# A change to a kernel

A Trainium2 kernel in raw Bass. Each change is traced through the code before it is run; then its result is given, and at the end why.

## The inputs

From the reference program:

~~~python
D_MODEL = 1024
BATCH = 1
SEQ = 256
DEPTH = 2
GRID_W = 64
CTX_LEN = 256
N_EVEN = (DEPTH + 1) // 2
N_ODD = DEPTH // 2
N_MOD = 6
NORM_EPS = 1e-6
ROPE_BASE = 10000.0
Q_BLOCK = 128
NEG_INF = -1e30
A_GROUPS = 4
A_GROUP_DIM = 128
A_WIDTH = A_GROUPS * A_GROUP_DIM
CHUNK = 128
B_HEADS = 4
B_HEAD_DIM = 64
B_WIDTH = B_HEADS * 2 * B_HEAD_DIM
EVEN_IN = 2 * A_WIDTH + 3 * B_WIDTH
C_HEADS = 8
C_HEAD_DIM = 64
C_WIDTH = C_HEADS * C_HEAD_DIM
WIN_H = 8
WIN_W = 16
D_HEADS = 4
D_NOPE = 64
D_ROPE = 32
D_VDIM = 128
Q_LORA = 256
KV_LORA = 128
D_WIDTH = D_HEADS * D_VDIM
ODD_IN = 3 * C_WIDTH + Q_LORA + KV_LORA + D_ROPE
MIX_WIDTH = A_WIDTH + B_WIDTH
D_FF = 2816
N_EXPERTS = 8
TOP_K = 2
D_FF_EXPERT = 3584
kernel_name = 'hybrid_diffusion_trunk'
~~~

The reference program's inputs, by name, type and shape:

~~~text
x: float32 [1, 256, 1024]
c: float32 [1, 1024]
ctx: float32 [1, 256, 1024]
c_ctx: float32 [1024]
w_mod: float32 [2, 1024, 6144]
b_mod: float32 [2, 6144]
norm_g: float32 [2, 4, 1024]
ev_w_in: float32 [1, 1024, 2560]
ev_w_out: float32 [1, 1024, 1024]
sgu_w: float32 [1, 4, 128, 128]
sgu_b: float32 [1, 4, 128]
sgu_g: float32 [1, 512]
diff_lq1: float32 [1, 64]
diff_lk1: float32 [1, 64]
diff_lq2: float32 [1, 64]
diff_lk2: float32 [1, 64]
diff_subln_g: float32 [1, 128]
ffn_w1: float32 [1, 1024, 2816]
ffn_w3: float32 [1, 1024, 2816]
ffn_w2: float32 [1, 2816, 1024]
od_w_in: float32 [1, 1024, 1952]
od_w_out: float32 [1, 1024, 1024]
na_rpb: float32 [1, 8, 15, 31]
mla_gq: float32 [1, 256]
mla_w_uq: float32 [1, 256, 384]
mla_gkv: float32 [1, 128]
mla_w_ukv: float32 [1, 128, 768]
router_w: float32 [1, 1024, 8]
moe_w1: float32 [1, 8, 1024, 3584]
moe_w3: float32 [1, 8, 1024, 3584]
moe_w2: float32 [1, 8, 3584, 1024]
~~~

## The kernel

This version passes the check below. Parts that the changes do not touch are left out, as marked.

~~~python
import math
import numpy as np
import concourse.bass as bass
from concourse import mybir
from contextlib import ExitStack
F32 = mybir.dt.float32
F32R = mybir.dt.float32r
I32 = mybir.dt.int32
U32 = mybir.dt.uint32
ALU = mybir.AluOpType
ACT = mybir.ActivationFunctionType
AX = mybir.AxisListType.X
P = 128
D = 1024
KT = D // P
CTX = 256
TOK = 512
SEQ = 256
# ... lines 19 to 29 left out
NE = 8
FFE = 3584
JE = FFE // 512
UNIT = 2048
NRAW = 6
NSPLIT = 2
NSP_E = 3
CAP = 128
# ... lines 38 to 78 left out
def weight_units(w):
# ... lines 80 to 83 left out
    units = mods(0, 1) + mods(4, 5)
    for s in range(10):
        units.append(("split", "ev", cols(w["ev_w_in"][0], 256 * s)))
# ... lines 87 to 89 left out
        if s == 2:
            units.append(("direct", "sgu", [(0, (4, P), w["sgu_w"][0].rearrange("g p q -> p g q"))]))
        if s >= 6:
            units += mods(2 * s - 4, 2 * s - 2)
    for s in range(4):
        units.append(("split", "evo", cols(w["ev_w_out"][0], 256 * s)))
# ... lines 96 to 103 left out
    units += [("split", "down", [(0, (2, D), down[:, 2 * s:2 * s + 2, :])]) for s in range(FT // 2)]
    units += mods(32, 36)
    od = w["od_w_in"][0]
    for s in OD_ORDER:
        units.append(("split", "od", cols(od, min(256 * s, OD_IN - 256))))
        if s == 1:
            units += mods(36, 40)
        if s == 2:
            units.append(("latent", "latent", [(0, (2, 384), w["mla_w_uq"][0].rearrange("(k p) n -> p k n", p=P)),
                                               (768, (768,), w["mla_w_ukv"][0])]))
# ... lines 114 to 120 stand in the diff
    order = [("a", 0), ("b", 0)]
    for j in range(1, JE):
        order += [("a", j), ("b", j), ("d", j - 1)]
    return order + [("d", JE - 1)]
ORDER = expert_order()
NU = 2 * len(ORDER)
NORM_USES = {"tmp": ("n1", "n2", "n3", "n4", "n5", "n6"), "h": ("n2", "n4", "n6"),
# ... lines 128 to 133 stand in the diff
    ctx = ExitStack()
    with ctx:
        def sb(name, shape, dt=F32):
            return ctx.enter_context(nc.sbuf_tensor(name, shape, dt))
        sems = {}
        def nsem(name, kind, v):
            return S("norm_" + kind), KT * NORM_USES[kind].index(name) + v
        def S(name):
            if name not in sems:
                sems[name] = ctx.enter_context(nc.semaphore(name))
            return sems[name]
        RAW = sb("raw_weights", [P, NRAW, UNIT])
        SPH = sb("split_high", [P, NSPLIT, UNIT], F32R)
        SPL = sb("split_low", [P, NSPLIT, UNIT], F32R)
        X = sb("residual", [P, KT, TOK])
# ... lines 149 to 162 stand in the diff
        BM = sb("b_mod_cols", [P, 96])
        VC = sb("vector_cols", [P, V_ALL])
        SC = sb("silu_c", [P, KT, 32])
        MROW = sb("mod_row_buffers", [P, 2, 512])
# ... lines 167 to 172 stand in the diff
        def ov(a, n, *shape):
            v = OV[:, a:a + n]
            if len(shape) == 2:
                return v.rearrange("p (a b) -> p a b", a=shape[0])
            return v
# ... lines 178 to 192 left out
        HFULL = Y[:, :, 256:512]
        YACC = [Y[:, 2 * i:2 * i + 2, 0:256] for i in range(4)]
        HTH = HH[:, 0:4, :].rearrange("p (t f) n -> p t (f n)", t=2)
        HTL = HL[:, 0:4, :].rearrange("p (t f) n -> p t (f n)", t=2)
        GROW, GE, SIL = [X[:, 2 * c:2 * c + 2, 0:256] for c in range(2)], X[:, 4:6, 0:256], X[:, 6:8, 0:256]
        GDIAG = X[:, 4:8, 0:256].rearrange("p a (b n) -> p a b n", b=2)
        RT = TAB[:, 0, :]
# ... lines 200 to 202 left out
        need, count = [], [0] * NRAW
        release, ns, nd = [], 0, 0
        split_at, direct_at, mod_at = [], [], []
        of = {}
# ... lines 207 to 231 left out
        def raw_of(r):
            return RAW[:, r % NRAW, :]
        def esplit(u):
            g = u % NSP_E
            if g < NSPLIT:
                return SPH[:, g, :], SPL[:, g, :]
            return (HH[:, 4:8, :].rearrange("p a b -> p (a b)"), HL[:, 4:8, :].rearrange("p a b -> p (a b)"))
# ... lines 239 to 262 left out
        N = {
            "n1": norm("n1", KT, ys(0), TOK, D, ("y_evac0", lambda t: t + 1)),
            "n2": norm("n2", KT, xs(0), TOK, D, ("norm_res", lambda t: nsem("n1", "res", t + 1)[1]), bank=4),
            "n3": norm("n3", KT, ys(0), TOK, D, ("ffn_evac", lambda t: t + 1), bank=0),
            "n4": norm("n4", KT, xs(0), TOK, D, ("norm_res", lambda t: nsem("n3", "res", t + 1)[1])),
            "n5": norm("n5", KT, ys(256), SEQ, D, ("y_evac1", lambda t: t + 1), bank=3),
            "n6": norm("n6", KT, xs(256), SEQ, D, ("norm_res", lambda t: nsem("n5", "res", t + 1)[1])),
# ... lines 270 to 317 left out
        def link(dve, ins):
            own_steps[0] += 1
            ins.then_inc(S("vector_step"), 1)
            dve.wait_ge(S("vector_step"), own_steps[0])
        def dve_rstd(dve, n):
            dve.wait_ge(*norm_root(n["name"]))
            dve.reciprocal(n["root"], n["root"]).then_inc(S("norm_recip"), 1)
# ... lines 325 to 345 left out
        def act_modulate(act, n, l, which, c0, full=False):
            a, sh = mod_vectors(l, which)
            nt, wd = n["nt"], n["width"]
            for t in range(nt):
# ... lines 350 to 357 left out
                if not full:
                    act.wait_ge(*nsem(n["name"], "h", t + 1))
                    act.activation(HH[:, t, c0:TOK], HF[:, t % 2, :wd], ACT.Copy).then_inc(S("norm_hh"), 1)
# ... lines 361 to 389 left out
        def act_split(act, s, j):
            r = split_at[s]
            if j == 0:
                act.wait_ge(S(f"raw{r % NRAW}"), need[r])
# ... lines 394 to 415 left out
        def unit_used(s):
            if s in of["down"]:
                d = of["down"].index(s)
                return S("gk_used"), 2 * d + (9 if d == FT // 2 - 1 else 2)
            return S("bank_full"), full_after[s]
# ... lines 421 to 458 left out
        def pe_mod_rows(pe, i, bank):
            r = mod_at[i]
            pe.wait_ge(S(f"raw{r % NRAW}"), need[r])
# ... lines 462 to 516 left out
        def act_mods(act, g0, g1, rows):
            for g in range(g0, g1):
# ... lines 519 to 521 left out
                act.activation(MROW[:, g % 2, :], PS[rows][:, :], ACT.Copy).then_inc(S("mod_rows"), 1)
        def dve_mods(dve, v0, v1, bank):
            l, m0, c0, n = v0 // 6, 8 * (v0 % 6), 16 * (v0 % 6), v1 - v0
            dve.wait_ge(S("mod_turned"), 2 * v1)
            dve.tensor_tensor(MOD[:, l, m0:m0 + 8 * n, :],
                              PS[bank][:, c0:c0 + 16 * n].rearrange("p (m v) -> p m v", v=2),
                              BM[:, 48 * l + m0:48 * l + m0 + 8 * n].rearrange("p (m o) -> p m o", o=1)
                              .to_broadcast([P, 8 * n, 2]), ALU.add).then_inc(S("mod_evac"), n)
            dve.wait_ge(S("mod_evac"), v1)
        def dve_first_pair(dve, g):
# ... lines 532 to 540 left out
            dve.scalar_tensor_tensor(VEC[:, 0, 0, 2 * g:2 * g + 2, :], MOD[:, 0, 8 + 2 * g:10 + 2 * g, :], 1.0, gain,
                                     ALU.add, ALU.mult).then_inc(S("first_affine"), 1)
        def act_first_tiles(act, g):
# ... lines 544 to 555 left out
            act.activation(HH[:, t, :], HF[:, 0, :], ACT.Copy).then_inc(S("norm_hh"), 1)
            act.wait_ge(S("first_odd"), g + 1)
            act.activation(HH[:, t + 1, :], HF[:, 1, :], ACT.Copy).then_inc(S("norm_hh"), 1)
# ... lines 559 to 606 left out
        def pe_attention(pe, a, units, between=lambda i: None):
# ... lines 608 to 640 left out
        def act_attention(act, a, units, between=lambda i: None):
            for i in range(len(units) + 3):
# ... lines 643 to 664 left out
                if i >= 4 and i % 2 == 0 and a == 1:
# ... lines 666 to 668 left out
                    act.activation(HH[dst], src, ACT.Copy).then_inc(S("o_high"), 1)
        def dve_attention(dve, a, units, between=lambda i: None):
            lag = 3 + a
            for i in range(len(units) + lag):
                between(i)
                if i < len(units):
# ... lines 675 to 681 left out
                    if u["bias"]:
                        dve.wait_ge(S("bias_ready"), i + 1)
                        local = PS[2 * (i % 2)][:, CTX:]
                        dve.tensor_tensor(local, local, BT[:, i % 2, :], ALU.add).then_inc(S("biased"), 1)
# ... lines 686 to 690 left out
                if 1 <= i <= len(units):
# ... lines 692 to 697 left out
                    if nm == 2:
                        link(dve, dve.tensor_scalar(PB[:, b + 1, :n], PB[:, b + 1, :n], SM[:, c + 5:c + 6],
                                                    SM[:, 1:2], ALU.mult, ALU.mult))
                        dve.scalar_tensor_tensor(PB[:, b, :n], PB[:, b, :n], SM[:, c + 4:c + 5], PB[:, b + 1, :n],
                                                 ALU.mult, ALU.add).then_inc(S(f"prob{a}"), 1)
# ... lines 703 to 722 left out
        def dve_sgu(dve, g):
# ... lines 724 to 733 left out
            dve.tensor_tensor(U[:, g, :], t1, U[:, g, :], ALU.mult).then_inc(S("sgu_out"), 1)
# ... lines 735 to 739 left out
        def pe_rope(pe, l, ready, tiles=range(8)):
            for i in tiles:
# ... lines 742 to 745 left out
                pe.matmul(PS[4 + i % 2][0:x.shape[0], :SEQ], r, x, start=True, stop=True).then_inc(S(f"rot{l}"), 1)
        def dve_rope(dve, l, tiles=range(8)):
            for i in tiles:
# ... lines 749 to 754 left out
                dve.tensor_tensor(t1, PS[4 + i % 2][0:n, :SEQ], s, ALU.mult).then_inc(S(f"rot_sin{l}"), 1)
                link(dve, dve.tensor_tensor(t2, x, c, ALU.mult))
                dve.wait_ge(S(f"rot_sin{l}"), i + 1)
                dve.tensor_tensor(x, t1, t2, ALU.add).then_inc(S(f"roped{l}"), 1)
# ... lines 759 to 763 left out
        def dve_key_rope(dve):
# ... lines 765 to 768 left out
            dve.tensor_tensor(KROT, t1, t2, ALU.add).then_inc(S("key_roped"), 1)
# ... lines 770 to 776 left out
        def _(sp):
# ... lines 778 to 782 left out
            sp.dma_start(OV[V_C:V_C + 8, P:2 * P], w["c_ctx"].rearrange("(m p) -> m p", p=P)).then_inc(S("rows_in"), 16)
# ... lines 784 to 787 left out
            sp.dma_start(OV[V_GKV:V_GKV + 1, P:2 * P], w["mla_gkv"]).then_inc(S("rows_in"), 16)
            sp.dma_start(OV[V_SUB:V_SUB + 1, P:2 * P], w["diff_subln_g"]).then_inc(S("rows_in"), 16)
# ... lines 790 to 794 left out
            def load(r):
                for off, shape, src in UNITS[r][2]:
# ... lines 797 to 800 left out
                    sp.dma_start(dst, src).then_inc(S(f"raw{r % NRAW}"), 16)
            def expert_load(b, e, u):
# ... lines 803 to 811 left out
                sp.dma_start(dst, src).then_inc(S(f"eraw{u % NRAW}"), 16)
            def experts(b):
                g0 = b * NE * NU
                for u in range(NRAW):
                    if b == 0:
                        sem, v = release[len(UNITS) - NRAW + (u - len(UNITS)) % NRAW]
                        sp.wait_ge(S(sem), v)
                    else:
                        sp.wait_ge(S("e_low"), g0 - NRAW + u + 1)
# ... lines 821 to 826 left out
                for u in range(NU - NRAW):
                    sp.wait_ge(S("e_low"), g0 + (NE - 1) * NU + u + 1)
                    expert_load(b, NE - 1, u + NRAW)
# ... lines 830 to 841 left out
            for r in range(len(UNITS)):
                if r == split_at[of["odo"][2]]:
                    load_bias()
                if r >= NRAW:
                    sem, v = release[r - NRAW]
# ... lines 847 to 849 left out
            sp.wait_ge(S("flag_ready"), 1)
            more = sp.value_load(SM[0:1, 60:61].bitcast(I32))
# ... lines 852 to 859 left out
        def _(pool):
            for i, k in enumerate(("diff_lq1", "diff_lk1", "diff_lq2", "diff_lk2")):
                pool.dma_start(OV[:, 256 + 64 * i:320 + 64 * i], bass.AP(w[k].tensor, 0, [[0, P], [1, 64]]))\
                    .then_inc(S("lambda_in"), 16)
# ... lines 864 to 869 stand in the diff
                mask = CON[:, C_MASK:C_MASK + GRID].rearrange("p (o n) -> p o n", o=1).to_broadcast([P, 4, GRID])
                neg = CON[:, C_NEG:C_NEG + GRID].rearrange("p (o n) -> p o n", o=1).to_broadcast([P, 4, GRID])
                pool.tensor_tensor(b, b, mask, ALU.mult).then_inc(S("masked"), 1)
                pool.wait_ge(S("masked"), i + 1)
                pool.tensor_tensor(b, b, neg, ALU.add).then_inc(S("bias_ready"), 1)
        @block.scalar
        def _(act):
            act.wait_ge(S("consts_in"), 16)
            act.activation(IDR[:, :], ident, ACT.Copy).then_inc(S("ident_r"), 1)
# ... lines 879 to 884 left out
            act.activation(SM[:, 4:6], SM[:, 2:4], ACT.Exp).then_inc(S("lam_exp"), 1)
            act.wait_ge(S("eps"), 1)
            act_table(act, ACT.Sqrt, 47)
            for t in range(TT):
                act.wait_ge(S(f"tokens_in{t // 2}"), 16)
                act.activation(SQUARED0[t], TOKENS[t], ACT.Square, accum_out=SM[:, 8 + t:9 + t])\
                   .then_inc(S("token_sums"), 1)
            act.wait_ge(S("token_sums"), TT)
            act.activation(SM[:, 12:16], SM[:, 8:12], ACT.Sqrt, bias=SM[:, 0:1], scale=1.0 / D)\
               .then_inc(S("token_root"), 1)
            for f in range(1, KT, 2):
                act.wait_ge(S("x_full"), f + 1)
                act.activation(X[:, f, :], PS[f % 4][:, :], ACT.Copy).then_inc(S("x_odd"), 1)
# ... lines 898 to 901 left out
            for g, s in run("ev"):
# ... lines 903 to 922 left out
                if s == 4:
                    act.wait_ge(S("sgu_var"), 1)
                    act.activation(SM[:, 36:40], SM[:, 28:32], ACT.Sqrt, bias=SM[:, 0:1]).then_inc(S("sgu_std"), 1)
            act.wait_ge(*unit_used(of["ev"][-1]))
            for g in range(4):
                act.wait_ge(S("sgu_out"), g + 1)
                act.activation(HH[:, g, :], U[:, g, :], ACT.Copy).then_inc(S("sgu_high"), 1)
# ... lines 930 to 938 left out
            for h in range(4):
                act_mods(act, 8 + h, 9 + h, 5)
                act.wait_ge(S("sub_out"), h + 1)
                act.activation(HH[:, 4 + h, :], OUN[:, h, :], ACT.Copy).then_inc(S("sub_high"), 1)
            for g, s in run("evo"):
                to(g + 1)
                for j in range(2):
                    act.wait_ge(*bank_full(g, j))
                    act.activation(Y[:, 2 * s + j, :], PS[j][:, :], ACT.Copy).then_inc(S("y_evac0"), 1)
# ... lines 948 to 966 left out
            for k in range(FT):
                act.wait_ge(S("g_done"), k + 1)
                if k == 0:
                    act.wait_ge(*unit_used(of["up"][-1]))
                if k >= 4:
                    act.wait_ge(S("gk_used"), k - 3)
                act.activation(HH[:, k % 4, :], G[:, k, :], ACT.Copy).then_inc(S("gk_high"), 1)
# ... lines 974 to 977 left out
            def act_latent(i0, i1):
                for i in range(i0, i1):
                    act.wait_ge(S("mla_full"), i + 1)
                    b = PS[2 + i % 2]
                    if i < 4:
                        act.activation(QD[0:96, i, :], b[0:96, :SEQ], ACT.Copy, scale=SCALE_D).then_inc(S("mla_evac"), 1)
                    elif i < 8:
                        act.activation(KD[0:64, i - 4, :], b[0:64, :], ACT.Copy).then_inc(S("mla_evac"), 1)
                    else:
                        act.activation(VD[:, i - 8, :], b[:, :], ACT.Copy).then_inc(S("mla_evac"), 1)
            for g, p, s in run_od():
# ... lines 989 to 998 left out
                for j in range(2):
# ... lines 1000 to 1004 left out
                    elif s < 4:
                        act.activation(KC[:, 2 * (s - 2) + j, :], b[:, :], ACT.Copy).then_inc(S("od_evac"), 1)
                    elif s < 6:
                        dst = VCT[:, 2 * j:2 * j + 2, 256 * (s - 4):256 * (s - 3)]
                        act.activation(dst, b[:, :].rearrange("p (t n) -> p t n", t=2), ACT.Copy)\
                           .then_inc(S("od_evac"), 1)
                    elif s == 6:
                        act.activation(CQ[:, j, :], b[:, :SEQ], ACT.Copy).then_inc(S("od_evac"), 1)
                    elif j == 0:
                        act.activation(CKV, b[:, :], ACT.Copy).then_inc(S("od_evac"), 1)
                    else:
                        act.activation(KD[64:96, 0, :], b[96:128, :], ACT.Copy).then_inc(S("od_evac"), 1)
                    to(min(g + 2, of["od"][-1]), j)
# ... lines 1018 to 1021 left out
            act.wait_ge(*unit_used(of["odo"][0] - 1))
# ... lines 1023 to 1027 left out
            for g, s in run("odo"):
                to(g + 1)
                for j in range(2):
                    act.wait_ge(*bank_full(g, j))
                    act.activation(Y[:, 2 * s + j, 256:512], PS[j][:, :SEQ], ACT.Copy).then_inc(S("y_evac1"), 1)
                    to(g + 2, j)
                for j in range(2):
                    act_square(act, N["n5"], 2 * s + j)
            act_root(act, N["n5"])
            act_mods(act, 22, 24, 5)
# ... lines 1038 to 1058 stand in the diff
                def xe_high(e, r):
                    act.wait_ge(S("xe_full"), 2 * (NE * b + e) + r + 1)
                    act.activation(XEH[:, 2 * r:2 * r + 2, :, :],
                                   PS[XBANK[r]][:, :].rearrange("p (f e n) -> p f e n", f=2, e=2),
                                   ACT.Copy).then_inc(S("xe_high"), 1)
                def gt_high(e, j):
                    act.wait_ge(S("gt_full"), e * JE + (JE * NE * b + j + 1))
                    act.activation(GTH[:, j % 2, :], PS[6][:, :], ACT.Copy).then_inc(S("gt_high"), 1)
                def ye_high(e):
                    for c in range(2):
# ... lines 1069 to 1072 left out
                        act.activation(YEH[:, 512 * c:512 * c + 512], PS[4 + c][:, :], ACT.Copy)\
                           .then_inc(S("ye_high"), 1)
                def onehot_turned():
                    for i in range(4):
                        act.wait_ge(S("pt_full"), 4 * b + i + 1)
                        act.activation(MPT[:, 2 * i:2 * i + 2, :], PS[CBANK[i]][:, :].rearrange("p (e n) -> p e n", e=2),
# ... lines 1079 to 1084 stand in the diff
                            if b == 0 and e == 0 and u < 2:
                                continue
                            act.wait_ge(S(f"eraw{u % NRAW}"), e * (16 * NU // NRAW)
                                        + (16 * (NE * NU // NRAW) * b + 16 * (u // NRAW + 1)))
                            act.wait_ge(S("e_slots"), e * NU + (g0 + u + 1))
                            act.activation(esplit(u)[0], RAW[:, u % NRAW, :], ACT.Copy).then_inc(S("e_high"), 1)
                            if u == NU - 2 and not last_of_pair(e):
                                gt_high(e, JE - 1)
                        if i == 0:
                            if e >= 1:
                                ye_high(e - 1)
# ... lines 1096 to 1099 left out
                        if kind == "a":
# ... lines 1101 to 1104 left out
                            if j >= 1:
                                gt_high(e, j - 1)
                        if kind == "d" and j == JE - 2 and last_of_pair(e):
                            xe_high(e + 1, 0)
                            xe_high(e + 1, 1)
                            gt_high(e, JE - 1)
                            xe_high(e + 1, 2)
                            xe_high(e + 1, 3)
                ye_high(NE - 1)
# ... lines 1114 to 1132 left out
        def _(dve):
            link(dve, dve.memset(SM[:, :], 0.0))
            dve.memset(SM[:, 0:1], EPS).then_inc(S("eps"), 1)
# ... lines 1136 to 1153 left out
            def even_tile(f):
                dve.wait_ge(S("x_full"), f + 1)
                dve.tensor_copy(X[:, f, :], PS[f % 4][:, :]).then_inc(S("x_even"), 1)
            def scaled_tile(t):
                dve.wait_ge(S("x_odd" if t % 2 else "x_even"), t // 2 + 1)
                dve.tensor_tensor(XN[t], X[:, t, :], PS[6][:, :], ALU.mult).then_inc(S("first_scaled"), 1)
# ... lines 1160 to 1177 left out
            dve.tensor_scalar(SM[:, 45:46], SM[:, 0:1], 1.0, None, ALU.mult).then_inc(S("mod_evac"), 2)
            for g, s in run("ev"):
                to(g + 1)
                if s == 3:
                    dve.wait_ge(S("direct_used"), 1)
# ... lines 1183 to 1208 left out
            dve.wait_ge(*unit_used(of["ev"][-1]))
# ... lines 1210 to 1215 left out
            for b in range(2):
                dve.wait_ge(*norm_root(f"sub{b}"))
                dve.reciprocal(N[f"sub{b}"]["root"], N[f"sub{b}"]["root"]).then_inc(S("norm_recip"), 1)
            for h in range(5):
                if h < 4:
                    b = h // 2
                    dve.wait_ge(S("norm_spread"), N[f"sub{b}"]["index"] + 1)
                    dve.scalar_tensor_tensor(OUN[:, h, :], OUN[:, h, :], SM[:, 24:25], N[f"sub{b}"]["rs"][h % 2],
                                             ALU.mult, ALU.mult).then_inc(S("sub_out"), 1)
# ... lines 1225 to 1240 left out
            for g, s in run("up"):
                to(g + 1)
                if s % 2 == 1:
                    p = s // 2
                    for j in range(2):
                        dve.wait_ge(*bank_full(g, j))
                        dve.wait_ge(S("silu_done"), 2 * p + j + 1)
                        dve.tensor_tensor(G[:, 2 * p + j, :], PS[(4 * p + 2 + j) % 6][:, :],
                                          Y[:, 2 * (p % 2) + j, :], ALU.mult).then_inc(S("g_done"), 1)
# ... lines 1250 to 1299 left out
            for k in range(KT):
                last = dve.tensor_scalar(GDIAG[:, k // 2, k % 2, :], ident, VEC[:, 1, 3, k, 1:2], None, ALU.mult)
            last.then_inc(S("grow_diag"), 1)
            def low_of(u):
                hi, lo = esplit(u)
                dve.tensor_tensor(lo, RAW[:, u % NRAW, :], hi.bitcast(F32), ALU.subtract).then_inc(S("e_low"), 1)
            dve.wait_ge(S("e_high"), 1)
# ... lines 1307 to 1309 left out
            IF = RT[:, 48:64].rearrange("p (t e) -> p t e", t=2)
            EXP, DIF, G1, G2 = RT[:, 64:66], RT[:, 66:68], RT[:, 68:70], RT[:, 70:72]
            SEL = RT[:, 80:96].rearrange("p (t e) -> p t e", t=2)
            GATE = RT[:, 96:112].rearrange("p (t e) -> p t e", t=2)
# ... lines 1314 to 1320 stand in the diff
            for t in range(2):
                last = dve.max(MX[:, t, :], LG[:, t, :])
            link(dve, last)
            for t in range(2):
                last = dve.max_index(IX[:, t, :], MX[:, t, :], LG[:, t, :])
            link(dve, last)
            dve.tensor_tensor(DIF, MX[:, :, 1], MX[:, :, 0], ALU.subtract).then_inc(S("top_diff"), 1)
            link(dve, dve.tensor_copy(IF, IX))
            iota8 = CON[:, C_IOTA:C_IOTA + NE]
            for t in range(2):
                dve.tensor_scalar(T1[:, t, :], iota8, IF[:, t, 0:1], None, ALU.is_equal)
                last = dve.tensor_scalar(T2[:, t, :], iota8, IF[:, t, 1:2], None, ALU.is_equal)
            link(dve, last)
            dve.tensor_tensor(SEL, T1, T2, ALU.add).then_inc(S("selected"), 1)
            for i in range(4):
                f, t = i // 2, i % 2
                dve.wait_ge(S("htok_high"), i + 1)
# ... lines 1338 to 1361 stand in the diff
                    dve.tensor_scalar(POS, POS, -float(CAP), None, ALU.add).then_inc(S("later_slots"), 1)
                    dve.wait_ge(S("later_slots"), 1)
                def xe_low(e, r):
                    dve.wait_ge(S("xe_high"), 2 * (NE * b + e) + r + 1)
                    dve.tensor_tensor(XEL[:, 2 * r:2 * r + 2, :, :],
                                      PS[XBANK[r]][:, :].rearrange("p (f e n) -> p f e n", f=2, e=2),
                                      XEH[:, 2 * r:2 * r + 2, :, :].bitcast(F32), ALU.subtract)\
                       .then_inc(S("xe_low"), 1)
                def onehot(e):
                    for t in range(2):
                        last = dve.tensor_scalar(MP[:, t, e, :], CON[:, C_IOTA:C_IOTA + P], POS[:, t, e:e + 1], None,
# ... lines 1373 to 1376 left out
                if b == 0:
                    dve.wait_ge(S("e_high"), 2)
                    low_of(1)
                for r in range(4):
                    xe_low(0, r)
# ... lines 1382 to 1387 stand in the diff
                        ysl = slice(512 * c, 512 * c + 512)
                        dve.tensor_tensor(YEL[:, ysl], PS[4 + c][:, :], YEH[:, ysl].bitcast(F32), ALU.subtract)\
                           .then_inc(S("ye_low"), 1)
                def gather(e):
                    for r in range(4):
# ... lines 1393 to 1395 left out
                        if b == 0 and e == 0:
                            dve.tensor_scalar(acc, part, GATE[:, t, e:e + 1], None, ALU.mult)\
                               .then_inc(S("comb_done"), 1)
                        else:
                            dve.scalar_tensor_tensor(acc, part, GATE[:, t, e:e + 1], acc, ALU.mult, ALU.add)\
                               .then_inc(S("comb_done"), 1)
                def gt_low(e, j):
                    dve.wait_ge(S("gt_high"), e * JE + (JE * NE * b + j + 1))
                    dve.tensor_tensor(GTL[:, j % 2, :], PS[6][:, :], GTH[:, j % 2, :].bitcast(F32), ALU.subtract)\
                       .then_inc(S("gt_low"), 1)
                for e in range(NE):
                    for i, (kind, j) in enumerate(ORDER):
                        for u in (2 * i, 2 * i + 1):
                            if b == 0 and e == 0 and u < 2:
                                continue
                            dve.wait_ge(S("e_high"), e * NU + (g0 + u + 1))
                            low_of(u)
                            if u == NU - 2 and not last_of_pair(e):
                                gt_low(e, JE - 1)
                        if i == 0:
                            if e >= 1:
                                ye_low(e - 1)
# ... lines 1418 to 1423 left out
                        if kind == "b":
# ... lines 1425 to 1428 left out
                            dve.tensor_tensor(GE, PS[2 * (j % 2) + 1][:, :].rearrange("p (a n) -> p a n", a=2), SIL,
                                              ALU.mult).then_inc(S("ge_free"), 1)
# ... lines 1431 to 1439 left out
            def finish(b):
# ... lines 1441 to 1446 left out
                dve.tensor_tensor(SM[:, 16:18], SM[:, 12:14], SM[:, 14:16], ALU.add).then_inc(S("out_sums"), 1)
# ... lines 1448 to 1450 left out
                for i in range(4):
                    dve.wait_ge(S("out_full"), i + 1)
                    dve.scalar_tensor_tensor(OUTT[:, i, :], OUTT[:, i, :], SM[:, 20 + i // 2:21 + i // 2],
                                             PS[(0, 1, 4, 5)[i]][:, :], ALU.mult, ALU.add).then_inc(S("out_ready"), 1)
# ... lines 1455 to 1464 left out
        def _(pe):
            pe.wait_ge(S("consts_in"), 16)
            pe.wait_ge(S("rows_in"), 8 * 16)
            pe.transpose(PS[0][:, 0:96], OV[0:96, 0:P], CON[0:96, C_ID:C_ID + 96]).then_inc(S("cols_full"), 1)
# ... lines 1469 to 1511 left out
            for g, s in run("ev"):
# ... lines 1513 to 1527 left out
                if s == 3:
                    r = direct_at[0]
                    pe.wait_ge(S(f"raw{r % NRAW}"), need[r])
# ... lines 1531 to 1533 left out
                    last.then_inc(S("direct_used"), 1)
# ... lines 1535 to 1592 left out
            def pe_latent(i0, i1):
                for i in range(i0, i1):
                    if i == 0:
                        pe.wait_ge(S(f"raw{r % NRAW}"), need[r])
# ... lines 1597 to 1649 left out
            for g, s in run("odo"):
# ... lines 1651 to 1655 left out
                pe_sum_pair(pe, N["n5"], s - 1)
            pe_sum_pair(pe, N["n5"], 3)
            pe_mod_rows(pe, 44, 5)
            pe_mod_rows(pe, 45, 5)
            pe_spread(pe, N["n5"])
# ... lines 1661 to 1686 stand in the diff
            pe.matmul(PS[5][:, 8:16], tri, SEL[:, 1, :], start=True, stop=False)
# ... lines 1688 to 1693 stand in the diff
            def experts(b):
                g0 = b * NE * NU
                def turn_onehots():
                    for i in range(4):
                        for e in range(2):
                            for t in range(2):
                                last = pe.matmul(PS[CBANK[i]][:, 256 * e + P * t:256 * e + P * t + P],
                                                 MP[:, t, 2 * i + e, :], IDR[:, :], start=True, stop=True)
                        last.then_inc(S("pt_full"), 1)
                def dispatch(e, r):
                    for f in range(2):
                        n = 0
                        for t in range(2):
                            for half in (HTH, HTL):
                                k = P * (2 * r + f)
                                last = pe.matmul(PS[XBANK[r]][:, 256 * f:256 * f + 256], half[:, t, k:k + P],
                                                 MP[:, t, e:e + 2, :], start=(n == 0), stop=(n == 3))
                                n += 1
# ... lines 1712 to 1718 stand in the diff
                def up(e, i, xkind, j):
                    bank = PS[2 * (j % 2) + (xkind == "b")]
                    for q in range(2):
                        u = 2 * i + q
                        pe.wait_ge(S("e_low"), e * NU + (g0 + u + 1))
                        if i == 0 and e % 2 == 0:
                            pe.wait_ge(S("xe_low"), 2 * (NE * b + e) + 2 * q + 2)
                        hi, lo = esplit(u)
                        for k in range(4):
                            a = slice(512 * k, 512 * k + 512)
                            kk = 4 * q + k
                            last = three(pe, bank[:, :], XEH[:, kk, e % 2, :], XEL[:, kk, e % 2, :], hi[:, a], lo[:, a],
# ... lines 1731 to 1734 left out
                def turn(e, j):
                    pe.wait_ge(S("ge_free"), e * JE + (JE * NE * b + j + 2))
                    if j >= 1:
                        pe.wait_ge(S("gt_low"), e * JE + (JE * NE * b + j))
# ... lines 1739 to 1743 left out
                def down(e, i, j, between=None):
                    pe.wait_ge(S("gt_low"), e * JE + (JE * NE * b + j + 1))
                    for q in range(2):
                        u = 2 * i + q
                        pe.wait_ge(S("e_low"), e * NU + (g0 + u + 1))
                        hi, lo = esplit(u)
                        by_half = e == NE - 1 and j == JE - 1 and q == 1
                        for k, c in ((0, 0), (1, 0), (0, 1), (1, 1)) if by_half else ((0, 0), (0, 1), (1, 0), (1, 1)):
                            kk = 2 * q + k
                            gs = slice(P * kk, P * kk + P)
                            a = slice(D * k + 512 * c, D * k + 512 * c + 512)
                            last = three(pe, PS[4 + c][:, :], GTH[:, j % 2, gs], GTL[:, j % 2, gs], hi[:, a],
# ... lines 1756 to 1763 left out
                def combine(e):
                    for r in range(4):
                        t, c = r % 2, r // 2
                        pe.wait_ge(S("ye_low"), 2 * (NE * b + e) + c + 1)
                        turned, y = MPT[:, e, P * t:P * t + P], slice(512 * c, 512 * c + 512)
                        pe.matmul(PS[CBANK[r]][:, :], turned, YEH[:, y], start=True, stop=False)
                        pe.matmul(PS[CBANK[r]][:, :], turned, YEL[:, y], start=False, stop=True)\
                          .then_inc(S("comb_full"), 1)
                for e in range(NE):
                    for i, (kind, j) in enumerate(ORDER):
                        if kind == "a":
                            if j >= 2:
                                pe.wait_ge(S("ge_free"), e * JE + (JE * NE * b + j))
                            if j == 1 and e == 0:
                                pe.wait_ge(S("mpt_done"), 4 * b + 4)
                            elif j == 1:
                                pe.wait_ge(S("comb_done"), 4 * (NE * b + e))
# ... lines 1781 to 1786 stand in the diff
                            if j >= 1:
                                turn(e, j - 1)
                        elif kind == "b":
                            up(e, i, "b", j).then_inc(S("e_slots"), 1)
# ... lines 1791 to 1804 left out
            def finish():
                for i in range(4):
                    for k in range(4):
                        src = X[:, 4 * (i % 2) + k, CTX + P * (i // 2):CTX + P * (i // 2) + P]
                        last = pe.transpose(PS[(0, 1, 4, 5)[i]][:, P * k:P * k + P], src, ident)
                    last.then_inc(S("out_full"), 1)
            more = pe.value_load(SM[0:1, 60:61].bitcast(I32))
# ... lines 1812 to 1816 left out
_INS = ["x", "c", "ctx", "c_ctx", "w_mod", "b_mod", "norm_g", "ev_w_in", "ev_w_out", "sgu_w", "sgu_b", "sgu_g",
        "diff_lq1", "diff_lk1", "diff_lq2", "diff_lk2", "diff_subln_g", "ffn_w1", "ffn_w3", "ffn_w2",
        "od_w_in", "od_w_out", "mla_gq", "mla_w_uq", "mla_gkv", "mla_w_ukv", "router_w",
# ... lines 1820 to 1835 left out
~~~

## The check

Each version is built for the chip and then run in the instruction-level simulator with its race detector on. The run must end, and the outputs must be finite and agree with the reference within bounds. A version can fail by a data race, a semaphore race, a deadlock, NaN or inf, wrong values, a read of memory that it has not written, or a refusal by the build. The simulator fills memory that was never written with NaN and refuses most reads of bytes that still belong to an earlier tile. The race detector takes semaphore waits and drains, with what follows from them, as order. Queue order serves between TensorE's matmuls and transposes, except in the row-tile case below; on another engine it does not order a compute instruction's write after an earlier compute instruction's read, whatever the distance. It also counts as data races, when nothing orders them, two engines on one PSUM bank and 32-partition quadrant, reads included; two matmuls from different row tiles of one tiling mode into one bank and quadrant; and two Pool instructions in which different Q7 cores both read or both write the same 16 partitions, the cores being counted from each operand's start partition. A wait on an engine's compute instruction covers its earlier compute instructions. Most reads of SBUF or PSUM bytes last written under another tensor's name are refused, padding included.

## Change 1, to the kernel above

~~~diff
--- before.py
+++ after.py
@@ -114,7 +114,6 @@
     units += mods(40, 44)
     units += [("split", "odo", cols(w["od_w_out"][0], 256 * s)) for s in range(4)]
     units += mods(44, 48)
-    units.append(("direct", "router", [(0, (KT, NE), w["router_w"][0].rearrange("(k p) n -> p k n", p=P))]))
     return units
 NORMS = ["sub0", "sub1", "n1", "n2", "n3", "n4", "cq", "ckv", "n5", "n6"]
 def expert_order():
@@ -128,6 +127,7 @@
              "hh": ("n0", "n2", "n4"), "hl": ("n0", "n2", "n4"), "res": ("n1", "n3", "n5")}
 XBANK = (7, 2, 3, 1)
 CBANK = (6, 7, 2, 3)
+GBANK = (6, 4)
 TBANK = (4, 7)
 OBANK = (5, 6)
 def trunk(nc, w, out):
@@ -149,14 +149,6 @@
         HH = sb("h_high", [P, KT, TOK], F32R)
         HL = sb("h_low", [P, KT, TOK], F32R)
         Y = sb("y", [P, KT, TOK])
-        OVS = ExitStack()
-        OV = OVS.enter_context(nc.sbuf_tensor("overlay", [P, 12288], F32))
-        OVS.close()
-        XEH, XEL = sb("xe_high", [P, KT, 2, CAP], F32R), sb("xe_low", [P, KT, 2, CAP], F32R)
-        GTH, GTL = sb("gt_high", [P, 2, 512], F32R), sb("gt_low", [P, 2, 512], F32R)
-        MP = sb("expert_onehot", [P, 2, NE, CAP], F32R)
-        MPT = sb("expert_onehot_t", [P, NE, SEQ], F32R)
-        YEH, YEL = sb("ye_high", [P, D], F32R), sb("ye_low", [P, D], F32R)
         CON = sb("constants", [P, C_ALL])
         TAB = sb("angles", [P, 4, SEQ])
         IDR = sb("ident_r", [P, P], F32R)
@@ -167,6 +159,15 @@
         MOD = sb("modulation", [P, 2, 48, 2])
         VEC = sb("affine", [P, 2, 4, KT, 2])
         SM = sb("small", [P, 64])
+        RW = sb("router_weights", [P, KT, NE])
+        OVS = ExitStack()
+        OV = OVS.enter_context(nc.sbuf_tensor("overlay", [P, 12288], F32))
+        OVS.close()
+        MP = sb("expert_onehot", [P, 2, NE, CAP], F32R)
+        MPT = sb("expert_onehot_t", [P, NE, SEQ], F32R)
+        XEH, XEL = sb("xe_high", [P, KT, 2, CAP], F32R), sb("xe_low", [P, KT, 2, CAP], F32R)
+        GTH, GTL = sb("gt_high", [P, 2, 512], F32R), sb("gt_low", [P, 2, 512], F32R)
+        YEH, YEL = sb("ye_high", [P, D], F32R), sb("ye_low", [P, D], F32R)
         PS = [ctx.enter_context(nc.psum_tensor(f"bank{i}", [P, 512], F32)) for i in range(8)]
         ident, ones = CON[:, C_ID:C_ID + P], CON[:, C_ONE:C_ONE + P]
         tri = CON[:, C_TRI:C_TRI + P]
@@ -864,6 +865,7 @@
             pool.wait_ge(*nsem("n0", "hl", KT))
             pool.dma_start(TAB[:, :, :].rearrange("p a b -> p (a b)"), w["angles"]).then_inc(S("angles_in"), 16)
             pool.dma_start(SBB, bass.AP(w["sgu_b"].tensor, 0, [[0, P], [1, 512]])).then_inc(S("sgu_b_in"), 16)
+            pool.dma_start(RW[:, :, :], w["router_w"][0].rearrange("(k p) n -> p k n", p=P)).then_inc(S("router_in"), 16)
             for i in range(NB_):
                 pool.wait_ge(S(f"toeplitz{i % 2}"), 32 * (i // 2 + 1))
                 b = BT[:, i % 2, :].rearrange("p (k n) -> p k n", k=4)
@@ -1038,21 +1040,17 @@
             act_squares(act, N["n6"])
             act_root(act, N["n6"])
             act_modulate(act, N["n6"], 1, 1, 256, full=True)
+            act.wait_ge(*unit_used(of["odo"][-1]))
+            for f in range(2):
+                act.wait_ge(S(f"eraw{f}"), 16)
+                act.activation(esplit(f)[0], RAW[:, f, :], ACT.Copy).then_inc(S("e_high"), 1)
+                act.wait_ge(S("htok_full"), f + 1)
+                for t in range(2):
+                    act.activation(HTH[:, t, 512 * f:512 * f + 512], PS[2 * t + f][:, :], ACT.Copy)\
+                       .then_inc(S("htok_high"), 1)
             act_table(act, ACT.Exp, 51)
-            act.wait_ge(*unit_used(of["odo"][-1]))
-            for u in range(2):
-                act.wait_ge(S(f"eraw{u}"), 16)
-                act.activation(esplit(u)[0], RAW[:, u, :], ACT.Copy).then_inc(S("e_high"), 1)
-            for i in range(4):
-                f, t = i // 2, i % 2
-                act.wait_ge(S("htok_full"), f + 1)
-                act.activation(HTH[:, t, 512 * f:512 * f + 512], PS[2 * t + f][:, :], ACT.Copy).then_inc(S("htok_high"), 1)
             act.wait_ge(S("top_diff"), 1)
             act.activation(RT[:, 64:66], RT[:, 66:68], ACT.Exp).then_inc(S("top_exp"), 1)
-            for c in range(2):
-                act.wait_ge(S("grow_full"), c + 1)
-                act.activation(GROW[c], PS[6 + c][:, :].rearrange("p (a n) -> p a n", a=2), ACT.Copy)\
-                   .then_inc(S("grow"), 1)
             act_table(act, ACT.Silu, 52)
             def experts(b):
                 g0 = b * NE * NU
@@ -1079,6 +1077,11 @@
                                        ACT.Copy).then_inc(S("mpt_done"), 1)
                 for r in range(4):
                     xe_high(0, r)
+                if b == 0:
+                    for c in range(2):
+                        act.wait_ge(S("grow_full"), c + 1)
+                        act.activation(GROW[c], PS[GBANK[c]][:, :].rearrange("p (a n) -> p a n", a=2), ACT.Copy)\
+                           .then_inc(S("grow"), 1)
                 for e in range(NE):
                     for i, (kind, j) in enumerate(ORDER):
                         for u in (2 * i, 2 * i + 1):
@@ -1314,7 +1317,7 @@
             T1 = RT[:, 112:128].rearrange("p (t e) -> p t e", t=2)
             T2 = RT[:, 128:144].rearrange("p (t e) -> p t e", t=2)
             POS = RT[:, 144:160].rearrange("p (t e) -> p t e", t=2)
-            dve.wait_ge(S("direct_used"), len(direct_at))
+            dve.wait_ge(S("logits"), 1)
             for t in range(2):
                 last = dve.tensor_copy(LG[:, t, :], PS[4 + t][:, 0:8])
             link(dve, last)
@@ -1338,24 +1341,11 @@
                 dve.tensor_tensor(HTL[:, t, 512 * f:512 * f + 512], PS[2 * t + f][:, :],
                                   HTH[:, t, 512 * f:512 * f + 512].bitcast(F32), ALU.subtract)\
                    .then_inc(S("htok_low"), 1)
-            dve.wait_ge(S("top_exp"), 1)
-            link(dve, dve.tensor_scalar(G1, EXP, 1.0, None, ALU.add))
-            link(dve, dve.reciprocal(G1, G1))
-            link(dve, dve.tensor_tensor(G2, G1, EXP, ALU.mult))
-            for t in range(2):
-                last = dve.tensor_scalar(T1[:, t, :], T1[:, t, :], G1[:, t:t + 1], None, ALU.mult)
-            link(dve, last)
-            for t in range(2):
-                last = dve.scalar_tensor_tensor(GATE[:, t, :], T2[:, t, :], G2[:, t:t + 1], T1[:, t, :],
-                                                ALU.mult, ALU.add)
-            link(dve, last)
             dve.wait_ge(S("positions"), 1)
             link(dve, dve.scalar_tensor_tensor(POS, PS[5][:, 0:16].rearrange("p (t e) -> p t e", t=2), 1.0, SEL,
                                           ALU.add, ALU.mult))
             link(dve, dve.tensor_scalar(POS, POS, -1.0, None, ALU.add))
             link(dve, dve.tensor_reduce(SM[:, 56:57], PS[5][:, 16:24], AX, ALU.max))
-            link(dve, dve.tensor_scalar(SM[:, 57:58], SM[:, 56:57], float(CAP), None, ALU.is_gt))
-            dve.tensor_copy(SM[:, 60:61].bitcast(I32), SM[:, 57:58]).then_inc(S("flag_ready"), 1)
             def experts(b):
                 g0 = b * NE * NU
                 if b:
@@ -1382,6 +1372,20 @@
                 for e in range(2, NE):
                     last = onehot(e)
                 last.then_inc(S("onehot"), 1)
+                if b == 0:
+                    dve.wait_ge(S("top_exp"), 1)
+                    link(dve, dve.tensor_scalar(G1, EXP, 1.0, None, ALU.add))
+                    link(dve, dve.reciprocal(G1, G1))
+                    link(dve, dve.tensor_tensor(G2, G1, EXP, ALU.mult))
+                    for t in range(2):
+                        last = dve.tensor_scalar(T1[:, t, :], T1[:, t, :], G1[:, t:t + 1], None, ALU.mult)
+                    link(dve, last)
+                    for t in range(2):
+                        last = dve.scalar_tensor_tensor(GATE[:, t, :], T2[:, t, :], G2[:, t:t + 1], T1[:, t, :],
+                                                        ALU.mult, ALU.add)
+                    link(dve, last)
+                    link(dve, dve.tensor_scalar(SM[:, 57:58], SM[:, 56:57], float(CAP), None, ALU.is_gt))
+                    dve.tensor_copy(SM[:, 60:61].bitcast(I32), SM[:, 57:58]).then_inc(S("flag_ready"), 1)
                 def ye_low(e):
                     for c in range(2):
                         dve.wait_ge(S("ye_high"), 2 * (NE * b + e) + c + 1)
@@ -1661,26 +1665,25 @@
             pe_mods(pe, 46, 48, 5, 7, turned=22)
             pe_sums(pe, N["n6"])
             pe_spread(pe, N["n6"])
-            r = direct_at[-1]
-            pe.wait_ge(S(f"raw{r % NRAW}"), need[r])
-            rw = raw_of(r)[:, 0:64].rearrange("p (k n) -> p k n", k=KT)
+            pe.wait_ge(S("router_in"), 16)
             pe.wait_ge(S("y_evac1"), 8)
             for k in range(KT):
                 pe.wait_ge(*nsem("n6", "h", k + 1))
                 for t in range(2):
-                    last = pe.matmul(PS[4 + t][:, 0:8], HFULL[:, k, P * t:P * t + P], rw[:, k, :],
+                    last = pe.matmul(PS[4 + t][:, 0:8], HFULL[:, k, P * t:P * t + P], RW[:, k, :],
                                      start=(k == 0), stop=(k == KT - 1))
                 if k == KT - 1:
-                    last.then_inc(S("direct_used"), 1)
+                    last.then_inc(S("logits"), 1)
                 for t in range(2):
                     last = pe.transpose(PS[2 * t + k // 4][:, P * (k % 4):P * (k % 4) + P],
                                         HFULL[:, k, P * t:P * t + P], ident)
                 if k % 4 == 3:
                     last.then_inc(S("htok_full"), 1)
+            def gain_rows(c):
+                pe.matmul(PS[GBANK[c]][:, :], ones, X[:, 4 + 2 * c:6 + 2 * c, 0:256], start=True, stop=True)\
+                  .then_inc(S("grow_full"), 1)
             pe.wait_ge(S("grow_diag"), 1)
-            for c in range(2):
-                pe.matmul(PS[6 + c][:, :], ones, X[:, 4 + 2 * c:6 + 2 * c, 0:256], start=True, stop=True)\
-                  .then_inc(S("grow_full"), 1)
+            gain_rows(0)
             pe.wait_ge(S("selected"), 1)
             SEL = RT[:, 80:96].rearrange("p (t e) -> p t e", t=2)
             pe.matmul(PS[5][:, 0:8], tri, SEL[:, 0, :], start=True, stop=True)
@@ -1688,6 +1691,7 @@
             pe.matmul(PS[5][:, 8:16], ones, SEL[:, 0, :], start=False, stop=True)
             pe.matmul(PS[5][:, 16:24], ones, SEL[:, 0, :], start=True, stop=False)
             pe.matmul(PS[5][:, 16:24], ones, SEL[:, 1, :], start=False, stop=True).then_inc(S("positions"), 1)
+            gain_rows(1)
             pe.wait_ge(S("htok_low"), 4)
             pe.sem_inc(S("e_slots"), NSP_E)
             pe.wait_ge(S("ident_r"), 1)
@@ -1712,7 +1716,6 @@
                     last.then_inc(S("xe_full"), 1)
                 if b:
                     pe.wait_ge(S("comb_done"), 4 * NE * b)
-                pe.wait_ge(S("grow"), 2)
                 pe.wait_ge(S("onehot_first"), b + 1)
                 for r in range(4):
                     dispatch(0, r)
@@ -1781,6 +1784,7 @@
                             up(e, i, "a", j).then_inc(S("e_slots"), 1)
                             if j == 0 and e == 0:
                                 pe.wait_ge(S("onehot"), b + 1)
+                                pe.wait_ge(S("grow"), 2)
                                 turn_onehots()
                             elif j == 0:
                                 combine(e - 1)
~~~

### Trace

1. Hunks, in order.
 - `weight_units`: the last `("direct", "router", ...)` unit goes. Touches `UNITS`, the RAW slots, `direct_at`, `direct_used`.
 - New `GBANK = (6, 4)`.
 - SBUF order: the overlay and its eight successors move behind `SM`; MP/MPT now precede XEH. New `RW` [P, 8, 8].
 - Pool: a DMA into `RW`, semaphore `router_in`.
 - Act: `e_high` and `htok_high` interleave, the Exp table call moves later, and the GROW copies move behind `xe_high(0, r)`.
 - DVE: waits on `logits`; the gate and flag work moves behind `onehot`.
 - PE: reads `RW`, increments `logits`, splits the gain rows around the positions, and moves its wait on `grow`.

2. RAW ring. Does removing one unit shift a slot that expert loading assumes? `release[len(UNITS) - NRAW + (u - len(UNITS)) % NRAW]` has an index congruent to u mod 6 for every length L. For L mod 6 = 1, u=0 gives L-6+5 = L-1, and (L-1) mod 6 = 0. With L one larger, u=0 gives L-6+4 = L-2, again 0 mod 6. `eraw{u}` are separate semaphores. The formula follows the length.

3. `direct_used`. One direct unit remains, `sgu`. PE increments it once at `s == 3`, and DVE waits for 1 there. The old second increment, PE's `direct_at[-1]` and DVE's `len(direct_at)` are gone together. The computation of `release` is left out; its inputs shrink consistently.

4. Space. Bytes per partition before the change: RAW 49152; SPH, SPL, X, HH, HL, Y 6*16384 = 98304; overlay 49152. These make 196608. TAB 4096, IDR 512, BM 384, SC 1024, MROW 4096, MOD 768, VEC 512, SM 256 add 11648, for 208256. CON and VC have sizes in left-out lines. Against about 208 KiB, about 4,600 bytes remain for them and the new 256.
 CON visibly needs ident, ones, tri and iota (128 each) and mask and neg (GRID = 64 each, as four fill 256 columns): 640 floats, 2560 bytes, plus rotation matrices. One or two 128-column matrices give 3072 or 3584. VC is filled from about 96 columns, 384 bytes. The sum then reaches at most 208256+3584+384+256 = 212480, under about 212,800. This leans on estimates, so a small risk stays.

5. Overlay fit. MP 2048 floats, MPT 2048, XEH+XEL 4096, GTH+GTL 2048, YEH+YEL 2048: 12288, exactly OV. `RW` lies before OV, so no freed bytes hold it.

6. Does the new overlay order put a writer on live OV bytes? MP now sits on OV[0:2048] and DVE writes it first. DVE reaches `onehot` after `htok_high` 4 and `positions`. Both follow PE's wait for all eight n6 `h` tiles, so attention, `odo`, the squares and their sums have finished. XEH/XEL are written later still, after `xe_full`. Each read follows a full write under the new name: MP experts 0 and 1 before `onehot_first`, the rest before `onehot`, and MPT through `mpt_done`. The OV view definitions are left out; on the printed chain nothing is live.

7. RW. `pool.dma_start(RW[:, :, :], ...)` has destination [128, 8, 8] and source p k n of the same shape, fp32 to fp32, with 32-byte contiguous runs. SWDGE posts the full 16, and PE holds `pe.wait_ge(S("router_in"), 16)` before the first matmul. `RW[:, k, :]` is [128, 8], dim 0 being partitions, the same fp32 moving operand as before. The Pool wait in front of it is an early norm, n0, so no cycle. Written, landed, then read.

8. Logits. k=7, t=1 carries `logits`, which covers t=0 as well. The Trainium skill's TensorE page says that MATMULs complete in program order. DVE waits for 1 and copies PS[4] and PS[5].

9. Act start. Order: wait for `odo` used; e_high 1; htok f=0, t=0 and 1 (PS[0], PS[2]); e_high 2; htok f=1 (PS[1], PS[3]). DVE uses `f, t = i // 2, i % 2`, the same sequence. The wait on `odo` still precedes the first write of SPH slot 0, SPH slot 1 and HTH. Can act hang on `eraw1` between the halves? That load needs a release from a unit consumed before n6, and SP issues experts(0) before its flag wait; otherwise the old order would also have waited in a circle, since the flag followed `htok_high`, which followed `eraw0`. DVE's `e_high` 2 wait comes after the htok loop, when act has passed it. No cycle.

10. Exp table. The call moves after the copies and still stands before `top_exp`; nothing between needs Exp. It uses column 51, away from 56 to 60.

11. Gain rows, c=0. Bank 6, after `grow_diag`, as before. Its result now waits until act's copy behind `xe_high(0, 3)`. PE writes in between go to 4, 5, dispatch banks 7, 2, 3, 1, and `up` bank 0. The next bank 6 writer is `turn_onehots` with CBANK[0] = 6, behind `pe.wait_ge(S("grow"), 2)`. Kept apart.

12. Gain rows, c=1. Bank 4 held logits t=0, which DVE reads into LG. PE writes bank 4 only after `selected`, and a `link` on the LG copy precedes `selected`. So there is no overlap. The next bank 4 writer is `down` for ("d", 0), fifth in ORDER, after the `grow` wait in ("a", 0). The positions in bank 5 are untouched.

13. Bank 7. `dispatch(0, 0)` no longer waits for `grow`, and bank 7 no longer carries gain. The earlier user there is the turned modulation, which DVE read before `mod_evac`; PE waits for `onehot_first`, a later DVE instruction. Banks 2, 3, 1 held the transposes: `htok_low` 4 covers DVE's reads, and each of those followed act's read through `htok_high`.

14. X regions. GDIAG is X[:, 4:8, 0:256]. gain_rows(1) reads X[:, 6:8], where act later writes SIL and DVE writes GE in X[:, 4:6]. Both need `up` results, issued by PE after the gain matmuls. GROW writes X[:, 0:4, 0:256], disjoint from GDIAG. The final GROW reader comes after experts, whose PE stream passed `grow` 2.

15. Cycle test for experts(0). PE: dispatches, `up` a0 (needs `xe_low`), waits `onehot`, `grow` 2, turns. Act: `xe_high` 0 to 3, GROW 0 and 1 (`grow_full` came long before), then its loop, where the turned copies must lie since `pt_full` comes from PE's ("a", 0). The exact call line is left out; a call before `xe_high` would already have deadlocked the old code. DVE: xe_low, onehot 2 to 7, `onehot` increment, then `top_exp`, which act issued before experts. No engine waits behind itself. For b=1 `grow` is still 2, so it passes.

16. Moved gate work. T1 and T2 are last written before SEL, and nothing rewrites them until the gate. T1 is rewritten in place after SEL read it; the POS links wait on later DVE steps, which cover that read. G1 and G2 chain by `link`, and EXP is read behind the wait on `top_exp`. GATE is linked before any `gather`. If the flag copy is late, does a reader see stale SM[60]? SP waits for `flag_ready`; PE's load comes after combines that depended on later DVE increments. SM[:, 56:57] is linked, and the onehots write MP only. Act's and DVE's own flag reads are left out, but the copy precedes DVE's whole expert loop.

17. Weighing. Nothing printed closes a cycle, shares a bank or leaves bytes unwritten. The riskiest new access is gain row c=1 in bank 4, closed by `pe.wait_ge(S("selected"), 1)` before it and `pe.wait_ge(S("grow"), 2)` after it. Residual risk: the 256 added bytes and the hidden OV views. The forecast is a pass.

Verdict before the run: it passes the check (chance of passing: 87 in 100).

### Result

The version passed the check. It also gave the right result on a Trainium2 chip.

## Why change 1 passed

A near version failed with a data race:

~~~text
PsumBankConflict: PSUM bank conflict (core 0): PE WRITE(bank6) and the earlier Activation READ(bank6) both use PSUM bank 6, partitions 0-31, and nothing orders them: the earlier instruction is Activation instruction #538 and engine PE is only synchronized with Activation instructions through #537.
Prior Instruction I-3031 : ACT Activation wait:S[grow_full]>=1 out=[dt.float32@residual_set:[[4096, 128], [512, 2], [1, 256]]] in=[dt.float32@bank6_set:[[512, 128], [1, 512]], 0, 1, 0] func=ActivationFunctionType.Copy  update:S[grow]++1
[cut]
~~~

From that version to this one:

~~~diff
--- before.py
+++ after.py
@@ -1780,5 +1780,4 @@
                             if j == 1 and e == 0:
                                 pe.wait_ge(S("mpt_done"), 4 * b + 4)
-                                pe.wait_ge(S("grow"), 2)
                             elif j == 1:
                                 pe.wait_ge(S("comb_done"), 4 * (NE * b + e))
@@ -1786,4 +1785,5 @@
                             if j == 0 and e == 0:
                                 pe.wait_ge(S("onehot"), b + 1)
+                                pe.wait_ge(S("grow"), 2)
                                 turn_onehots()
                             elif j == 0:
~~~

The risky spot is bank 6. `GBANK = (6, 4)` puts the first gain row there, and the change moves act's copy of it behind `xe_high(0, r)`. It also removes `pe.wait_ge(S("grow"), 2)` from in front of the first dispatches. `CBANK = (6, 7, 2, 3)` makes `turn_onehots()` the next printed PE writer of bank 6. `pe.wait_ge(S("onehot"), b + 1)` does not cover the copy. The latest signal of act that DVE's `onehot` increment follows is `xe_high`, whose last increment precedes the copy. Only `pe.wait_ge(S("grow"), 2)`, directly before `turn_onehots()`, orders PE after both copies.

The near version had that wait at `j == 1`, after `turn_onehots()` had already written bank 6. Its message names a PE WRITE of bank 6 against Activation #538. That instruction waits for `grow_full`>=1, writes the residual and updates `grow`, so it is the copy with c = 0. PE was synchronized only through #537, likely the last `xe_high`.

Bank 4 is less exposed: its next printed writer is `down` in ("d", 0), behind even the late wait.

The deciding rule is the check's: two engines on one bank and 32-partition quadrant must be ordered, reads included. The Trainium skill's PSUM page describes the same collision as a hardware error. The near version on a chip: not run.

The trace in hindsight. The forecast was right. Step 11 decided it: it names `CBANK[0] = 6`, `turn_onehots` and the `grow` wait between them, which is the pair in the near version's message. Step 12 closes bank 4 and step 15 shows that the wait makes no cycle. Step 4 estimated CON and VC, whose sizes are in left-out lines; the build settles that the space fits. Step 6 rested on hidden OV views, step 9 on the left-out place where SP calls its experts, and steps 15 and 16 on left-out call and flag-read lines. The pass settles these doubts for the simulator, and the chip run gave the right result.

To carry over. When an evacuating copy is moved later on its own engine and the matching wait is moved too, find the first matmul that rewrites that PSUM bank and check that the wait stands before it. A wait on a third engine covers the copy only if that engine had by then waited, directly or through other engines' waits, for the copy or for a later compute instruction or drain of the copying engine.
